# A change to a kernel

A Trainium2 kernel in raw Bass. Each change is traced through the code before it is run; then its result is given, and at the end why.

## The inputs

From the reference program:

~~~python
D_MODEL = 1024
BATCH = 1
SEQ = 512
DEPTH = 2
CHUNK = 64
N_MEM = 256
HEAD_DIM = 64
N_HEADS = D_MODEL // HEAD_DIM
DECAY_LORA = 64
AAA_LORA = 64
GATE_LORA = 128
GN_EPS = 64e-5
N_MIX = 6
SB_BLOCK = 128
X_HEADS = 4
X_HEAD_DIM = D_MODEL // X_HEADS
N_GROUPS = 4
EXPERTS_PER_GROUP = 8
TOP_K = 2
D_EXPERT = 256
NORM_EPS = 1e-6
N_RWKV = (DEPTH + 1) // 2
N_SB = DEPTH // 2
kernel_name = "rwkv7_stickbreak_memx_hmoe_trunk"
_drawn_inputs = setup_inputs
def setup_inputs(seed: int = 0) -> dict:
    key = jax.random.key(seed)
    ks = iter(jax.random.split(key, 48))
    f32 = jnp.float32
    C, H, N = D_MODEL, N_HEADS, HEAD_DIM
    G, E, F = N_GROUPS, EXPERTS_PER_GROUP, D_EXPERT
    def nrm(shape, scale):
        return jax.random.normal(next(ks), shape, f32) * scale
    def gain(shape):
        return 1.0 + nrm(shape, 0.02)
    return {
        "x": nrm((BATCH, SEQ, C), 1.0),
        "mem": nrm((BATCH, N_MEM, C), 1.0),
        "norm_mix": gain((DEPTH, C)),
        "norm_cross": gain((DEPTH, C)),
        "norm_ffn": gain((DEPTH, C)),
        "norm_mem": gain((C,)),
        "norm_final": gain((C,)),
        "rw_mix": jax.random.uniform(next(ks), (N_RWKV, N_MIX, C), f32),
        "rw_wr": nrm((N_RWKV, C, C), C ** -0.5),
        "rw_wk": nrm((N_RWKV, C, C), C ** -0.5),
        "rw_wv": nrm((N_RWKV, C, C), C ** -0.5),
        "rw_w0": jax.random.uniform(next(ks), (N_RWKV, C), f32, -2.5, 1.0),
        "rw_w1": nrm((N_RWKV, C, DECAY_LORA), C ** -0.5),
        "rw_w2": nrm((N_RWKV, DECAY_LORA, C), 0.5 * DECAY_LORA ** -0.5),
        "rw_a0": nrm((N_RWKV, C), 0.5),
        "rw_a1": nrm((N_RWKV, C, AAA_LORA), C ** -0.5),
        "rw_a2": nrm((N_RWKV, AAA_LORA, C), 0.5 * AAA_LORA ** -0.5),
        "rw_g1": nrm((N_RWKV, C, GATE_LORA), C ** -0.5),
        "rw_g2": nrm((N_RWKV, GATE_LORA, C), GATE_LORA ** -0.5),
        "rw_kk": 1.0 + nrm((N_RWKV, C), 0.1),
        "rw_ka": 1.0 + nrm((N_RWKV, C), 0.1),
        "rw_rk": nrm((N_RWKV, H, N), 0.1),
        "rw_lnx_w": gain((N_RWKV, C)),
        "rw_lnx_b": nrm((N_RWKV, C), 0.02),
        "rw_wo": nrm((N_RWKV, C, C), C ** -0.5),
        "sb_wqkv": nrm((N_SB, C, 3 * C), C ** -0.5),
        "sb_wo": nrm((N_SB, C, C), C ** -0.5),
        "xa_wq": nrm((DEPTH, C, C), C ** -0.5),
        "xa_wkv": nrm((C, 2 * C), C ** -0.5),
        "xa_wo": nrm((DEPTH, C, C), C ** -0.5),
        "moe_wg": nrm((DEPTH, C, G), C ** -0.5),
        "moe_bg": nrm((DEPTH, G), 0.01),
        "moe_we": nrm((DEPTH, C, G * E), C ** -0.5),
        "moe_be": nrm((DEPTH, G * E), 0.01),
        "moe_w1": nrm((DEPTH, G, E, C, F), C ** -0.5),
        "moe_w3": nrm((DEPTH, G, E, C, F), C ** -0.5),
        "moe_w2": nrm((DEPTH, G, E, F, C), F ** -0.5),
    }
def setup_inputs(seed=0):
    import zlib
    import numpy as np
    out = dict(_drawn_inputs(seed))
    spreads = {}
    factors = {'norm_cross': 5.488, 'norm_final': 7.486, 'moe_bg': 3.335, 'moe_be': 4.36}
    for name, (base, spread) in spreads.items():
        noise = np.random.default_rng([zlib.crc32(name.encode()), seed]).standard_normal(out[name].shape)
        drawn = base * np.exp(spread * noise) if base else spread * noise
        out[name] = __import__('jax').numpy.asarray(drawn.astype(out[name].dtype))
    for name, factor in factors.items():
        out[name] = (out[name] * factor).astype(out[name].dtype)
    return out
~~~

## The kernel

This version passes the check below. Parts that the changes do not touch are left out, as marked.

~~~python
from contextlib import ExitStack
import concourse.bass as bass
from concourse import mybir
F32 = mybir.dt.float32
I32 = mybir.dt.int32
ALU = mybir.AluOpType
ACT = mybir.ActivationFunctionType
AX = mybir.AxisListType
P = 128
C = 1024
T = 512
NT = T // P
KC = C // P
NPAIR = KC
HD = 64
CH = 64
NCH = T // CH
# ... lines 18 to 22 left out
F = 256
# ... lines 24 to 33 left out
PLAN = [
    ("w1", 1, "A"), ("a1", 1, "A"), ("g1", 1, "A"),
    ("wr", 8, "A"), ("wk", 8, "A"), ("wv", 8, "A"),
# ... lines 37 to 49 left out
UNITS = ["wr", "wr", "wk", "wk", "wv", "wv",
         "memkv", "memkv", "memkv", "memkv", "rwo", "rwo", "xq0", "xq0", "xo0", "xo0",
         "sqkv", "sqkv", "sqkv", "sqkv", "sqkv", "sqkv", "so", "so",
         "xq1", "xq1", "xo1", "xo1"]
STEPS = [("XRa", "B"), ("RbXT", "B"), ("A", "F"), ("C", "F"), ("X2T", "B"), ("R2", "B"), ("RW", "F"), ("VaT", "F"),
         ("R3", "B"), ("Q2", "F"), ("QZ", "F"), ("WV", "F"), ("RPG", "B"), ("H", "B"), ("Q4TZ2", "F"), ("Q4", "F"),
         ("BK", "F"), ("YL", "B"), ("Q8", "F"), ("Z3", "F"), ("Z4", "F")]
STEP_NO = {}
for _it in range(-1, NPAIR):
    for _name, _part in STEPS:
# ... lines 60 to 70 stand in the diff
        for _name, _part in _order:
            _j = _it + 1 if _part == "F" else _it
            if 0 <= _j < NPAIR:
                _numbers[_name, _j] = len(_numbers) + 1
def banks_of(it):
    return (3, 1, 2, 0) if it % 2 == 0 else (0, 1, 2, 3)
def trunk(nc, A, out, scratch):
    ctx = ExitStack()
    with ctx:
# ... lines 80 to 82 left out
        def S(name):
            if name not in sems:
                sems[name] = ctx.enter_context(nc.semaphore(name))
            return sems[name]
        def gate(eng):
            eng.nop().then_inc(S("gates"), 1)
        PS = ctx.enter_context(nc.psum_tensor("PS", [P, 8, 512], F32))
# ... lines 90 to 106 left out
        def at(k1024, shape):
            n = 1
            for s in shape:
                n *= s
            o = int(k1024 * 1024)
            assert o + n <= ARENA, (o, n)
            return split(arena[:, o:o + n], shape)
# ... lines 114 to 119 left out
        K_ = at(0, [KC, T])
        R_ = at(4, [KC, T])
        V_ = at(8, [KC, T])
# ... lines 123 to 126 left out
        KK = at(12, [KC, T])
        SG = at(16, [KC, T])
        AS = at(20, [KC, T])
# ... lines 130 to 142 left out
        mU16s, mU64i, mL16s, mLoff = [masks[:, n, 0:HD] for n in (0, 1, 3, 4)]
# ... lines 144 to 156 left out
        ringW = ring[:, :, :, :].rearrange("p r k n -> p (r k n)")
        def unit(u, n, w):
            return split(ringW[:, 512 * u:512 * u + n * w], [n, w])
        NM = 2 * NT
        BT = [at(28 + 0.5 * m, [T]) for m in range(2)]
        KT = [at(29 + 0.5 * m, [T]) for m in range(2)]
        GT = at(30, [NCH, P])
        Hs = at(31, [NCH, P])
# ... lines 165 to 189 stand in the diff
        mem_rows = at(26, [M // P, C])
        mem_tn = at(14, [M // P, C])
        mem_xT = at(24, [KC, M])
        memK = at(28, [KC, M])
        memV = at(30, [M // P, C])
        def src8(w):
            return w.rearrange("(p k) n -> p k n", k=KC)
        def srcn(w):
            return w.rearrange("(k p) n -> p k n", p=P)
        def unit_source(u):
            name = UNITS[u]
            i = u - UNITS.index(name)
            if name in ("wr", "wk", "wv"):
# ... lines 203 to 260 left out
        def constants(pool):
# ... lines 262 to 284 left out
            blocks(U64s, CH)
            sel(U64s[:, :], ALU.is_gt, 0.0, 0, [[1, P]], -1)
            blocks(U64i, CH)
# ... lines 288 to 290 left out
            blocks(Loff, CH)
# ... lines 292 to 296 left out
            for k in (0, 1, 3, 4):
                pool.tensor_tensor(masks[:, k, 0:HD], masks[:, k, 0:HD], masks[:, k, HD:P], ALU.add)\
# ... lines 299 to 301 left out
            pool.tensor_tensor(masks[:, 1, HD:P], U64s[:, 0:HD], U64s[:, HD:P], ALU.add).then_inc(S("const_ready"), 1)
# ... lines 303 to 319 left out
        def norm_vec(vec, name, src, tn):
            nt = dict(NORMS)[name]
            vec.wait_ge(S("norm_squares"), TILE0[name] + nt)
            vec.tensor_scalar(rms[:, 0:nt], sumsq[:, 0:nt], 1.0 / C, EPS, ALU.mult, ALU.add)\
# ... lines 324 to 364 left out
        def project_T(pe, g0, u0, xt, n, ready, chunks=range(8)):
            for j in chunks:
# ... lines 367 to 371 left out
                for k in range(KC):
                    if j == 0:
                        ready(pe, k)
                    ins = pe.matmul(PS[:, g % NBANK, 0:n], ring[:, u % RING, k, P * (j % 4):P * (j % 4) + P],
                                    xt[:, k, 0:n], start=(k == 0), stop=(k == KC - 1))
                ins.then_inc(S("proj_filled"), 1)
        def project_tok(pe, g0, u0, xt, ready, tiles=NT):
            for half in range(2):
                unit_arrived(pe, u0 + half)
                for t in range(tiles):
                    g = g0 + tiles * half + t
                    bank_free(pe, g)
                    for k in range(KC):
                        if half == 0 and t == 0:
                            ready(pe, k)
                        ins = pe.matmul(PS[:, g % NBANK, :], xt[:, k, P * t:P * t + P],
                                        ring[:, (u0 + half) % RING, k, :], start=(k == 0), stop=(k == KC - 1))
# ... lines 389 to 392 left out
        def evac_tok(act, g0, dst, tiles=NT):
            for half in range(2):
                for t in range(tiles):
                    act.activation(dst[:, t, 512 * half:512 * half + 512], group_out(act, g0 + tiles * half + t),
                                   ACT.Copy).then_inc(S("proj_out_A"), 1)
        def add_to_h(vec, g0, ready=None):
            for half in range(2):
                for t in range(NT):
                    if ready and half == 0:
                        ready(vec, t)
                    v = h[:, t, 512 * half:512 * half + 512]
                    vec.tensor_tensor(v, v, group_out(vec, g0 + NT * half + t), ALU.add)\
                        .then_inc(S("proj_out_V"), 1)
        MIXES = [("w1", 1), ("a1", 4), ("g1", 5), ("wr", 0), ("wk", 2), ("wv", 3)]
        LORA_AT = {"w1": (0, 64), "a1": (64, 64), "g1": (128, 128)}
        def rwkv_mix_vec(vec):
# ... lines 409 to 414 left out
            for n, (name, i) in enumerate(MIXES):
# ... lines 416 to 418 left out
                for k in range(KC):
                    vec.scalar_tensor_tensor(out=xm[n % 2][:, k, :], in0=dx[:, k, :], scalar=mixT[:, i, k:k + 1],
                                             in1=xT[:, k, :], op0=ALU.mult, op1=ALU.add).then_inc(S("mixed"), 1)
        def rwkv_proj_pe(pe):
            pe.wait_ge(S("small_in"), SMALL)
            pe.transpose(PS[:, 5, 0:7 * KC], prow[:, :], ident[0:7 * KC, 0:7 * KC]).then_inc(S("prm_turned"), 1)
            for n, (name, _) in enumerate(MIXES):
# ... lines 426 to 438 left out
                elif name == "wv":
# ... lines 440 to 445 left out
        def rwkv_proj_act(act):
# ... lines 447 to 449 left out
            evac_T(act, FIRST["wr"], R_)
            evac_T(act, FIRST["wk"], K_)
            rates_act(act)
            evac_T(act, FIRST["wv"], V_, chunks=range(2))
            act.wait_ge(S("pre_norm"), KC)
            act.activation(KK[:, :, :], KK[:, :, :], ACT.Sqrt).then_inc(S("kk_root"), 1)
# ... lines 456 to 458 left out
            evac_T(act, FIRST["wv"], V_, chunks=range(2, 8))
        def prm_vec(vec):
# ... lines 461 to 463 left out
            vec.tensor_scalar(one_ka[:, :], prm[:, 3, :], -1.0, 1.0, ALU.mult, ALU.add).then_inc(S("prm_ready"), 1)
# ... lines 465 to 476 left out
        def norms_pe(pe):
            pe.wait_ge(S("pre_sig"), 2 * KC)
            for j in range(KC):
# ... lines 480 to 482 left out
                pe.matmul(PS[:, 4 + j % 4, :], hones[:, :], KK[:, j, :], start=True, stop=True)\
                    .then_inc(S("pre_summed"), 1)
        def rates_act(act):
            act.wait_ge(S("prm_ready"), 2)
            act.wait_ge(S("mixed"), KC * len(MIXES))
            for j in range(KC):
# ... lines 489 to 491 left out
                act.activation(AS[:, j, :], PS[:, 5 + 2 * (j % 2), :], ACT.Sigmoid, bias=prm[:, 1, j:j + 1])\
                    .then_inc(S("pre_sig"), 1)
            for j in range(KC):
                group_evacuated(act, FIRST["wk"] + j)
                act.activation(KK[:, j, :], K_[:, j, :], ACT.Square, scale=prm[:, 2, j:j + 1]).then_inc(S("pre_sq"), 1)
        def rwkv_pre_vec(vec):
            vec.memset(notfirst, 1.0).then_inc(S("notfirst_ready"), 1)
            vec.wait_ge(S("notfirst_ready"), 1)
            vec.memset(split(notfirst, [NCH, CH])[:, :, 0:1], 0.0).then_inc(S("notfirst_ready"), 1)
# ... lines 501 to 503 left out
            for j in range(KC):
                vec.wait_ge(S("pre_summed"), j + 1)
                vec.tensor_scalar(KK[:, j, :], PS[:, 4 + j % 4, :], 1e-24, None, ALU.max).then_inc(S("pre_norm"), 1)
            vec.wait_ge(S("kk_root"), 1)
            for j in range(KC):
                vec.reciprocal(KK[:, j, :], KK[:, j, :]).then_inc(S("kk_recip"), 1)
                vec.wait_ge(S("kk_recip"), j + 1)
                vec.scalar_tensor_tensor(out=KK[:, j, :], in0=K_[:, j, :], scalar=prm[:, 2, j:j + 1],
                                         in1=KK[:, j, :], op0=ALU.mult, op1=ALU.mult).then_inc(S("kk_ready"), 1)
        def half(hh):
            return slice(HD * hh, HD * hh + HD)
        def filled(eng, step, j):
            eng.wait_ge(S("rows0_filled"), STEP_NO[step, j] + 1)
            eng.wait_ge(S("rows1_filled"), STEP_NO[step, j] + 1)
        def moved(eng, name, j):
            eng.wait_ge(S("pair_act_out" if (name, j) in ACT_NO else "pair_vec_out"),
                        ACT_NO[name, j] if (name, j) in ACT_NO else VEC_NO[name, j])
        def two_banks(b, lo, n, w):
            return PS[:, 2 * b:2 * b + 2, lo:lo + n * w].rearrange("p k (t d) -> p k t d", t=n)
        def eight(m):
            return m.rearrange("p (k t) d -> p k t d", k=2)
        def spread(m, w):
            return m.unsqueeze(1).unsqueeze(1).to_broadcast([P, 2, NT, w])
        def sums(vec, p):
# ... lines 528 to 533 left out
            vec.tensor_tensor_scan(S_, notfirst, SG[:, p, :], 0.0, ALU.mult, ALU.add).then_inc(S("sum_ready"), 1)
            vec.wait_ge(S("sum_ready"), p + 1)
            s3 = split(S_, [NCH, CH])
            vec.tensor_tensor(split(Pe, [NCH, CH]), s3, s3[:, :, CH - 1:CH].to_broadcast([P, NCH, CH]),
                              ALU.subtract).then_inc(S("gap_after"), 1)
        def factor_b(vec, p):
            vec.wait_ge(S("k2_ready"), p + 1)
            vec.wait_ge(S("pi_ready"), p + 1)
            vec.tensor_tensor(KT[p % 2], k2, Pi, ALU.mult).then_inc(S("factors"), 1)
            vec.wait_ge(S("b_ready"), p + 1)
            vec.tensor_tensor(BT[p % 2], bb, Pi, ALU.mult).then_inc(S("factors"), 1)
        def factor_rk(vec, p):
            vec.wait_ge(S("gap_before"), p + 1)
            vec.scalar_tensor_tensor(out=SG[:, p, :], in0=R_[:, p, :], scalar=prm[:, 4, p:p + 1], in1=k2,
                                     op0=ALU.mult, op1=ALU.mult).then_inc(S("factors"), 1)
        def factor_a(vec, p):
            vec.wait_ge(S("pp_ready"), p + 1)
            vec.wait_ge(S("b_ready"), p + 1)
            vec.scalar_tensor_tensor(out=KK[:, p, :], in0=KK[:, p, :], scalar=-1.0, in1=Pp,
                                     op0=ALU.mult, op1=ALU.mult).then_inc(S("factors"), 1)
        def factor_r(vec, p):
            vec.wait_ge(S("pf_ready"), p + 1)
            vec.wait_ge(S("factors"), 5 * p + 3)
            vec.tensor_tensor(R_[:, p, :], R_[:, p, :], Pf, ALU.mult).then_inc(S("factors"), 1)
        def k2_step(act, p):
# ... lines 559 to 561 left out
            act.activation(k2, AS[:, p, :], ACT.Identity, bias=one_ka[:, p:p + 1], scale=prm[:, 3, p:p + 1])\
                .then_inc(S("k2_step"), 1)
        def exponentials(act, p):
# ... lines 565 to 571 left out
            act.activation(PC[:, p % 2, :], split(S_, [NCH, CH])[:, :, CH - 1], ACT.Exp, scale=-DECAY_C)\
# ... lines 573 to 578 left out
        def pair_pool(pool):
# ... lines 580 to 582 left out
            def gaps_and_keys(p):
# ... lines 584 to 588 left out
                pool.tensor_tensor(k2, k2, K_[:, p, :], ALU.mult).then_inc(S("k2_ready"), 1)
                pool.wait_ge(S("kk_ready"), p + 1)
                pool.wait_ge(S("b2k2_ready"), 2 * p)
                pool.tensor_tensor(bb, KK[:, p, :], AS[:, p, :], ALU.mult).then_inc(S("b_ready"), 1)
            def decays(j):
                pool.wait_ge(S("pc_ready"), j + 1)
                if j:
                    moved(pool, "gt1", j - 1)
# ... lines 597 to 599 left out
            def state_keys(p):
# ... lines 601 to 603 left out
                pool.tensor_tensor(AS[:, p, :], bb, Pe, ALU.mult).then_inc(S("b2k2_ready"), 1)
                pool.tensor_tensor(K_[:, p, :], k2, Pe, ALU.mult).then_inc(S("b2k2_ready"), 1)
# ... lines 606 to 608 left out
            pool.wait_ge(S("proj_filled"), FIRST["wv"] + 8)
            pool.tensor_copy(MI[:, :, HD:P], ident2[:, :].unsqueeze(1).to_broadcast([P, NM, HD]))\
# ... lines 611 to 619 left out
        def pair_act(act):
            def out(dst, src):
                act.activation(dst, src, ACT.Copy).then_inc(S("pair_act_out"), 1)
            for it in range(-1, NPAIR):
                W = banks_of(it)
                j, f, p = it, it + 1, it + 2
                if j >= 0:
                    filled(act, "XRa", j)
                    out(eight(XR[:, :, 0:P]), two_banks(W[0], 0, NT, P))
# ... lines 629 to 636 stand in the diff
                    out(eight(NR[:, :, HD:P]), two_banks(W[3], NT * HD, NT, HD))
                if p < NPAIR:
                    k2_step(act, p)
                if j >= 0:
                    filled(act, "R3", j)
                    out(eight(R3), two_banks(W[0], 0, NT, P))
                if f < NPAIR:
                    filled(act, "Q2", f)
                    out(eight(Q2), two_banks(W[1], 0, NT, HD))
                    filled(act, "QZ", f)
                    moved(act, "zo", f)
                    out(eight(QZ[:, :, 0:HD]), two_banks(W[2], 0, NT, P)[:, :, :, 0:HD])
                    filled(act, "WV", f)
                    out(eight(WVt), two_banks(W[3], 0, NT, HD))
                if j >= 0:
                    filled(act, "H", j)
                    if j == 0:
                        act.wait_ge(S("zeros_ready"), 3)
                    for a in range(2):
                        out(Hs.rearrange("p (t q) d -> p q t d", q=2)[half(a), :, :, half(a)],
# ... lines 657 to 670 stand in the diff
                    filled(act, "Z4", f)
                    out(eight(Z4), two_banks(W[2], 0, NT, HD))
                if j >= 0:
                    act.wait_ge(S("y_filled"), j + 1)
                    out(K_[:, j, :].rearrange("p (t q d) -> p q t d", q=2, d=HD), two_banks(W[0], 0, NT, HD))
        def pair_vec(vec):
            factor_b(vec, 0)
            factor_rk(vec, 0)
            factor_a(vec, 0)
            factor_r(vec, 0)
            eye = spread(ident2[:, :], HD)
            for it in range(-1, NPAIR):
                W = banks_of(it)
# ... lines 684 to 692 stand in the diff
                        .then_inc(S("pair_vec_out"), 1)
                    vec.tensor_tensor(eight(NR[:, :, 0:HD]), two_banks(W[3], 0, NT, HD), spread(mLoff, HD), ALU.mult)\
                        .then_inc(S("pair_vec_out"), 1)
# ... lines 696 to 701 stand in the diff
                    vec.tensor_tensor(eight(RW[f % 2]), two_banks(W[2], 0, NT, P), spread(mRW, P), ALU.mult)\
                        .then_inc(S("pair_vec_out"), 1)
                if p < NPAIR:
                    sums(vec, p)
                if f < NPAIR:
                    filled(vec, "QZ", f)
                    vec.tensor_tensor(eight(QZ[:, :, HD:P]), two_banks(W[2], 0, NT, P)[:, :, :, HD:P], eye, ALU.add)\
# ... lines 709 to 715 stand in the diff
                    if j == 0:
# ... lines 717 to 726 stand in the diff
                    if j >= 0:
                        moved(vec, "h1", j)
                        vec.wait_ge(S("state_filled"), (NCH - 2) * j + c)
                        vec.tensor_tensor(Hs[:, c, :], PS[:, 2 * W[1] + 1, P * (c % 2):P * (c % 2) + P], Hs[:, c, :], ALU.add)\
                            .then_inc(S("state_out"), 1)
                state(1)
                if p < NPAIR:
                    factor_b(vec, p)
                state(2)
                if p < NPAIR:
                    factor_rk(vec, p)
                state(3)
# ... lines 739 to 744 stand in the diff
                    vec.tensor_tensor(V_[:, f, :], V_[:, f, :], PS[:, 2 * W[1], :], ALU.mult).then_inc(S("bonus_out"), 1)
                state(5)
                if p < NPAIR:
                    factor_a(vec, p)
                state(6)
                if p < NPAIR:
                    factor_r(vec, p)
        def pair_pe(pe):
            ra = arena[:, 0:4 * 8192].rearrange("p (x y) -> p x y", y=8192)
            def quads(emit):
                for t in range(NT):
                    for r, c in ((0, 0), (1, 1), (0, 1), (1, 0)):
                        ins = emit(t, r, c)
                        if t == NT - 1 and r != c:
                            ins.then_inc(S(f"rows{r}_filled"), 1)
            def mm(out, lhs, rhs, start=True):
                return pe.matmul(out, lhs, rhs, start=start, stop=True, skip_group_check=True)
            def chunk(t, q):
                return slice(P * t + CH * q, P * t + CH * q + CH)
            def eye(r):
                return ident2[half(r), :]
            def at_chunk(m, r, n, lo=0, hi=HD):
                return m[half(r), n, lo:hi]
            group_evacuated(pe, FIRST["wv"] + 7)
            pe.wait_ge(S("pre_norm"), KC)
            pe.wait_ge(S("zeros_ready"), 3)
            for it in range(-1, NPAIR):
                W = banks_of(it)
                j, f = it, it + 1
# ... lines 774 to 779 stand in the diff
                                             at_chunk(NR, r, NT * (r ^ c) + t, 0, P)))
                    pe.wait_ge(S("bonus_out"), j + 1)
                    def rb_xt(t, r, c):
                        mm(spot(1, t, r, c, HD), at_chunk(Z4, r, NT * c + t), at_chunk(WVt, r, NT * c + t))
# ... lines 784 to 796 stand in the diff
                    quads(lambda t, r, c: mm(spot(3, t, r, c, HD), KK[half(r), f, chunk(t, r ^ c)],
                                             BT[f % 2][half(r), chunk(t, r ^ c)]))
                if closing:
                    moved(pe, "xra", j)
                    moved(pe, "xt", j)
# ... lines 802 to 821 stand in the diff
                    quads(lambda t, r, c: mm(spot(0, t, r, c, P), at_chunk(X2TI, r, NT * c + t),
                                             at_chunk(R2, r, NT * c + t, 0, P)))
                if opening:
                    quads(lambda t, r, c: mm(spot(1, t, r, c, HD), at_chunk(MI, r, NT * (r ^ c) + t),
                                             at_chunk(Md, r, NT * (r ^ c) + t)))
                    moved(pe, "rw", f)
                    quads(lambda t, r, c: mm(spot(2, t, r, c, P), at_chunk(Md, r, NT * (r ^ c) + t),
                                             at_chunk(MI, r, NT * (r ^ c) + t, 0, P)))
                    moved(pe, "at", f)
                    quads(lambda t, r, c: mm(spot(3, t, r, c, HD), at_chunk(RW[f % 2], r, NT * (r ^ c) + t, HD, P),
# ... lines 832 to 858 stand in the diff
                def state(c):
                    if closing:
                        if c == 1:
                            moved(pe, "gt1", j)
                            moved(pe, "h1", j)
                        else:
                            pe.wait_ge(S("state_out"), (NCH - 2) * j + c - 1)
                        pe.matmul(PS[:, 2 * W[1] + 1, P * (c % 2):P * (c % 2) + P], GT[:, c, :], Hs[:, c - 1, :],
                                  start=True, stop=True).then_inc(S("state_filled"), 1)
                state(1)
# ... lines 869 to 897 stand in the diff
                        .then_inc(S("bonus_filled"), 1)
                state(5)
                if opening:
                    moved(pe, "q8i", f)
                    moved(pe, "z3", f)
                    quads(lambda t, r, c: mm(spot(2, t, r, c, HD), at_chunk(Q8I, r, NT * c + t),
                                             at_chunk(Z3, r, NT * c + t)))
                state(6)
                if closing:
                    filled(pe, "YL", j)
                    for c in range(1, NCH):
                        if c == NCH - 1:
                            pe.wait_ge(S("state_out"), (NCH - 2) * j + c - 1)
                        ins = pe.matmul(PS[:, 2 * W[0] + c % 2, HD * (c // 2):HD * (c // 2) + HD], Hs[:, c - 1, :],
                                        Rpp[:, CH * c:CH * c + CH], start=False, stop=(c == NCH - 1),
# ... lines 913 to 937 left out
        def gn_vec(vec):
            for j in range(KC):
                vec.wait_ge(S("gn_summed"), j + 1)
                vec.scalar_tensor_tensor(out=YT[:, j, :], in0=PS[:, 4 + j % 2, :], scalar=-1.0 / HD, in1=YT[:, j, :],
                                         op0=ALU.mult, op1=ALU.add).then_inc(S("gn_centred"), 1)
        def post_vec(vec):
# ... lines 944 to 950 left out
            for j in range(KC):
                vec.wait_ge(st, j + 1)
                vec.tensor_scalar(YT[:, j, :], YT[:, j, :], prm[:, 5, j:j + 1], prm[:, 6, j:j + 1],
                                  ALU.mult, ALU.add).then_inc(st, 1)
            for j in range(KC):
                vec.wait_ge(st, KC + j + 1)
                vec.tensor_tensor(YT[:, j, :], YT[:, j, :], V_[:, j, :], ALU.add).then_inc(st, 1)
# ... lines 958 to 1040 left out
            def out(x):
                for v in range(2):
                    act.activation(oT[:, 2 * x + v, :], group_out(act, FIRST[f"xv{l}"] + 2 * x + v), ACT.Copy)\
                        .then_inc(S("proj_out_A"), 1)
# ... lines 1045 to 1142 left out
        def sb_act(act):
            def copy_q(j, parity):
                for a in range(2):
                    act.activation(qs[parity][a][half(a), :], qTS[half(a), j, :], ACT.Copy)\
                        .then_inc(S("sb_q_copied"), 1)
            def out(j):
                act.wait_ge(S("sb_summed"), j + 2)
                act.activation(oTS[:, j, :], PS[:, 6, :], ACT.Copy).then_inc(S("sb_oT"), 1)
# ... lines 1151 to 1168 left out
        def sb_vec(vec):
# ... lines 1170 to 1172 left out
            for parity in range(2):
                for a in range(2):
                    vec.memset(qs[parity][a][half(1 - a), :], 0.0).then_inc(S("sb_ones"), 1)
# ... lines 1176 to 1194 left out
        def sb_pe(pe):
# ... lines 1196 to 1199 left out
            def body(i, parity):
# ... lines 1201 to 1219 left out
                for s in range(NT):
                    for a in range(2):
                        ins = pe.matmul(PS[half(a), 6, P * s:T], vs[:, s, half(a)], attT[a][:, s, P * s:T],
# ... lines 1223 to 1238 left out
        w13 = [[split(slot(p, a)[:, 0:4096], [2, KC, F]) for a in range(2)] for p in range(2)]
        w2e = [[split(slot(p, a)[:, 4096:6144], [2, C]) for a in range(2)] for p in range(2)]
        w13x = [at(12 + 4 * a, [2, KC, F]) for a in range(2)]
# ... lines 1242 to 1244 left out
        sig = at(27, [F])
        hid = at(27.25, [F])
# ... lines 1247 to 1352 left out
        def moe_route_vec(vec, l):
            norm_vec(vec, f"ffn{l}", h, tnE)
            xT_evac(vec, f"ffn{l}", xTE, 1)
            step = S("route_step")
            done = [ROUTE_STEPS * l]
            def do(ins):
                ins.then_inc(step, 1)
                done[0] += 1
                vec.wait_ge(step, done[0])
# ... lines 1362 to 1369 left out
            do(vec.tensor_tensor(lg, PS[:, 4, 0:256].rearrange("p (t n) -> p t n", t=NT)[:, :, 0:G + NE],
                                 bge.unsqueeze(1).to_broadcast([P, NT, G + NE]), ALU.add))
# ... lines 1372 to 1380 left out
            do(vec.tensor_reduce(gsum, sc[:, :, 0:G], AX.X, ALU.add))
            do(vec.tensor_scalar(tmp[:, :, 0:G], mel[:, :, 0:G], -1.0, BIG, ALU.add, ALU.mult))
            for t in range(NT):
                ins = vec.tensor_tensor(mel[:, t, :].rearrange("p (g e) -> p g e", g=G),
                                        el[:, t, :].rearrange("p (g e) -> p g e", g=G),
                                        tmp[:, t, 0:G].unsqueeze(2).to_broadcast([P, G, E]), ALU.add)
                if t == NT - 1:
                    do(ins)
            for O, v, m in ((O1, v1, mel), (O2, v2, mel2)):
# ... lines 1390 to 1394 left out
                if O is O1:
                    do(vec.scalar_tensor_tensor(out=mel2, in0=O1, scalar=-2 * BIG, in1=mel, op0=ALU.mult, op1=ALU.add))
            do(vec.memset(OO[:, NT, :], 0.0))
            do(vec.memset(cum[:, 0, :], 0.0))
            do(vec.tensor_tensor(OO[:, 0:NT, :], O1, O2, ALU.add))
            for t in range(NT):
                ins = vec.tensor_tensor(cum[:, t + 1, :], cum[:, t, :], OO[:, t, :], ALU.add)
# ... lines 1402 to 1405 left out
            def of_choice(dst, m, by_tile=False):
# ... lines 1407 to 1411 left out
                do(vec.tensor_reduce(dst, tmp2, AX.X, ALU.add))
# ... lines 1413 to 1422 left out
            do(vec.tensor_reduce(ov[:, 0, :], c3[:, 0:NE, :], AX.X, ALU.add))
            do(vec.tensor_tensor_scan(ov[:, 1, :], ones[:, 0:NE], ov[:, 0, :], 0.0, ALU.mult, ALU.add))
            do(vec.tensor_tensor(ov[:, 2, :], ov[:, 1, :], ov[:, 0, :], ALU.subtract))
            do(vec.tensor_scalar(ov[:, 2, :], ov[:, 2, :], float(NE - 1), None, ALU.add))
# ... lines 1427 to 1430 left out
            do(vec.tensor_reduce(q8, c3[:, 0:8, :], AX.X, ALU.add))
            do(vec.scalar_tensor_tensor(out=s8, in0=q8, scalar=-float(BLK), in1=r8, op0=ALU.mult, op1=ALU.add))
            do(vec.tensor_tensor(b8, q8, o8, ALU.add))
            do(vec.tensor_scalar(g8, q8, 0.0, None, ALU.is_gt))
            do(vec.tensor_scalar(c8, b8, -float(NPE), None, ALU.add))
            for m, first in ((b8, e8), (c8, h8)):
                do(vec.tensor_tensor(m, m, first, ALU.subtract))
                do(vec.tensor_tensor(m, m, g8, ALU.mult))
                do(vec.tensor_tensor(m, m, first, ALU.add))
            do(vec.tensor_scalar(n8, g8, -1.0, 1.0, ALU.mult, ALU.add))
            do(vec.tensor_tensor(n8, n8, p8, ALU.mult))
            do(vec.tensor_tensor(s8, s8, n8, ALU.add))
            if l:
                vec.wait_ge(S("yg_in3"), 32)
            do(vec.scalar_tensor_tensor(out=c4[:, 9:11, :], in0=bs[:, 0:2, :], scalar=float(BLK), in1=bs[:, 2:4, :],
                                        op0=ALU.mult, op1=ALU.add))
# ... lines 1447 to 1456 left out
            vec.tensor_scalar(table[:, :], PS[:, 5, 0:NCOL], float(NO_ROW), None, ALU.add)\
# ... lines 1458 to 1460 left out
            vec.tensor_tensor(out_row[:, :], no_row, slot_row[:, :], ALU.add).then_inc(S("out_rows_known"), 1)
# ... lines 1462 to 1464 left out
            do(vec.tensor_reduce(overf[:, 0:16], c4_, AX.X, ALU.add))
# ... lines 1466 to 1469 left out
            do(vec.tensor_scalar(den, ed, 1.0, None, ALU.add))
# ... lines 1471 to 1475 left out
        def moe_rows_out(sp, l):
            for t in range(NT):
                sp.wait_ge(S("norm_rows"), TILE0[f"ffn{l}"] + t + 1)
                sp.dma_start(scratch["rows"][P * t:P * t + P, :], tnE[:, t, :]).then_inc(S("rows_out"), 16)
# ... lines 1480 to 1524 left out
        def gather(pool, p, rows, index):
            return pool.indirect_dma_start(out=xg[p][0:rows, :], out_offset=None, in_=scratch["rows"],
# ... lines 1527 to 1562 left out
        def moe_combine_vec(vec, l):
            for t in range(NT):
                vec.wait_ge(S(f"yg_in{t}"), 32 * (l + 1))
                for k, w in enumerate((wA, wB)):
                    if k:
                        vec.wait_ge(S("h_half"), NT * l + t + 1)
                    vec.scalar_tensor_tensor(out=h[:, t, :], in0=yg[2 * t + k], scalar=w[:, t:t + 1], in1=h[:, t, :],
                                             op0=ALU.mult, op1=ALU.add)\
# ... lines 1571 to 1673 left out
        def moe_vec(vec, l):
            def turned(j, p):
                vec.wait_ge(S(f"xg_free{p}"), (NPE // 2 + 1) * l + j + 2)
                xgT_out(vec, l, p, P).then_inc(S("xgT_ready"), 1)
# ... lines 1678 to 1725 left out
        def further_pe(pe, l):
            st = S(f"over_step{l}")
            def step(at_step, k):
# ... lines 1729 to 1891 left out
def kernel(**inputs):
# ... lines 1893 to 1902 left out
    scratch = {
        "rows": nc.dram_tensor("normed_rows", (T, C), F32, kind="Internal").ap(),
        "blocks": nc.dram_tensor("expert_rows", (NBLK * BLK, C), F32, kind="Internal").ap(),
# ... lines 1906 to 1909 left out
~~~

## The check

Each version is built for the chip and then run in the instruction-level simulator with its race detector on. The run must end, and the outputs must be finite and agree with the reference within bounds. A version can fail by a data race, a semaphore race, a deadlock, NaN or inf, wrong values, a read of memory that it has not written, or a refusal by the build. The simulator fills memory that was never written with NaN and refuses most reads of bytes that still belong to an earlier tile.

## Change 1, to the kernel above

~~~diff
--- before.py
+++ after.py
@@ -60,11 +60,10 @@
         _j = _it + 1 if _part == "F" else _it
         if 0 <= _j < NPAIR:
             STEP_NO[_name, _j] = len(STEP_NO)
-ACT_OUTS = [("xra", "B"), ("xt", "B"), ("rb", "B"), ("r2", "B"), ("v", "F"), ("at", "F"), ("r3", "B"), ("q2", "F"),
-            ("q2t", "F"), ("wv", "F"), ("h0", "B"), ("h1", "B"), ("q4tz2", "F"), ("bk", "F"), ("z3", "F"), ("z4", "F"),
-            ("y", "B")]
-VEC_OUTS = [("rbt", "F"), ("mdt", "F"), ("md", "F"), ("nf", "F"), ("x2ti", "B"), ("rw", "F"), ("zo", "F"), ("rpp", "B"),
-            ("gt0", "B"), ("gt1", "B"), ("q4", "F"), ("q8i", "F")]
+ACT_OUTS = [("xra", "B"), ("xt", "B"), ("rb", "B"), ("v", "F"), ("at", "F"), ("r3", "B"), ("q2", "F"),
+            ("q2t", "F"), ("wv", "F"), ("h0", "B"), ("h1", "B"), ("q4t", "F"), ("bk", "F"), ("z4", "F"), ("y", "B")]
+VEC_OUTS = [("rbt", "F"), ("mdt", "F"), ("md", "F"), ("nf", "F"), ("x2ti", "B"), ("r2", "B"), ("rw", "F"), ("zo", "F"),
+            ("rpp", "B"), ("gt0", "B"), ("gt1", "B"), ("z2", "F"), ("q4", "F"), ("q8i", "F"), ("z3", "F")]
 ACT_NO, VEC_NO = {}, {}
 for _order, _numbers in ((ACT_OUTS, ACT_NO), (VEC_OUTS, VEC_NO)):
     for _it in range(-1, NPAIR):
@@ -165,25 +164,24 @@
         dPC = at(33.5, [NCH, HD])
         MI = at(24, [NM, P])
         NR = at(25, [NM, P])
-        RBT = [at(26 + 0.5 * m, [NM, HD]) for m in range(2)]
+        R2 = at(26, [NM, P])
         Md = at(27, [NM, HD])
         Z4 = at(27.5, [NM, HD])
         Q8I = Md
         RW = [unit(2 * m, NM, P) for m in range(2)]
         Vt = [unit(4 + m, NM, HD) for m in range(2)]
-        BK = unit(6, NM, P)
-        Q2 = unit(8, NM, HD)
+        RBK = [unit(6 + 3 * m, NM, 3 * HD) for m in range(2)]
+        Q2 = unit(12, NM, HD)
         Z3 = Q2
-        QZ = unit(9, NM, P)
-        Q4 = unit(11, NM, HD)
-        Q4TZ2 = unit(12, NM, P)
-        WVt = unit(14, NM, HD)
-        XR = unit(15, NM, 3 * HD)
-        R3 = unit(15, NM, P)
-        XT = unit(18, NM, HD)
-        Rpp = ringW[:, 512 * 19:512 * 20]
-        X2TI = unit(20, NM, HD)
-        R2 = unit(21, NM, P)
+        QZ = unit(13, NM, P)
+        Q4 = unit(15, NM, HD)
+        Q4TZ2 = unit(16, NM, P)
+        WVt = unit(18, NM, HD)
+        XR = unit(19, NM, 3 * HD)
+        R3 = unit(19, NM, P)
+        XT = unit(22, NM, HD)
+        X2TI = unit(23, NM, HD)
+        Rpp = ringW[:, 512 * 23:512 * 24]
         YT = at(0, [KC, T])
         Ysq = at(16, [KC, T])
         Ysd = at(20, [KC, T])
@@ -629,8 +627,6 @@
                     filled(act, "RbXT", j)
                     out(eight(XT), two_banks(W[1], NT * HD, NT, HD))
                     out(eight(XR[:, :, P:3 * HD]), two_banks(W[1], 0, NT, HD))
-                    filled(act, "R2", j)
-                    out(eight(R2), two_banks(W[1], 0, NT, P))
                 if f < NPAIR:
                     filled(act, "VaT", f)
                     out(eight(Vt[f % 2]), two_banks(W[3], 0, NT, HD))
@@ -657,14 +653,12 @@
                             two_banks(W[1], 0, NT, HD)[half(a)])
                 if f < NPAIR:
                     filled(act, "Q4TZ2", f)
-                    out(eight(Q4TZ2), two_banks(W[2], 0, NT, P))
+                    out(eight(Q4TZ2[:, :, 0:HD]), two_banks(W[2], 0, NT, P)[:, :, :, 0:HD])
                 if p < NPAIR:
                     exponentials(act, p)
                 if f < NPAIR:
                     filled(act, "BK", f)
-                    out(eight(BK), two_banks(W[3], 0, NT, P))
-                    filled(act, "Z3", f)
-                    out(eight(Z3), two_banks(W[3], 0, NT, HD))
+                    out(eight(RBK[f % 2][:, :, HD:3 * HD]), two_banks(W[3], 0, NT, P))
                 if p < NPAIR:
                     exponentials_of_gaps(act, p)
                 if f < NPAIR:
@@ -684,9 +678,10 @@
                 j, f, p = it, it + 1, it + 2
                 if f < NPAIR:
                     filled(vec, "A", f)
-                    vec.tensor_tensor(eight(RBT[f % 2]), two_banks(W[2], 0, NT, HD), spread(mU64i, HD), ALU.mult)\
+                    products = two_banks(W[2], 0, NT, P)
+                    vec.tensor_tensor(eight(RBK[f % 2][:, :, 0:HD]), products[:, :, :, 0:HD], spread(mU64i, HD), ALU.mult)\
                         .then_inc(S("pair_vec_out"), 1)
-                    vec.tensor_tensor(eight(MI[:, :, 0:HD]), two_banks(W[2], NT * HD, NT, HD), spread(mU16s, HD),
+                    vec.tensor_tensor(eight(MI[:, :, 0:HD]), products[:, :, :, HD:P], spread(mU16s, HD),
                                       ALU.mult).then_inc(S("pair_vec_out"), 1)
                     filled(vec, "C", f)
                     vec.tensor_tensor(eight(Md), two_banks(W[3], 0, NT, HD), spread(mL16s, HD), ALU.mult)\
@@ -696,6 +691,9 @@
                 if j >= 0:
                     filled(vec, "X2T", j)
                     vec.tensor_tensor(eight(X2TI), two_banks(W[0], 0, NT, HD), eye, ALU.add)\
+                        .then_inc(S("pair_vec_out"), 1)
+                    filled(vec, "R2", j)
+                    vec.tensor_tensor(eight(R2), two_banks(W[1], 0, NT, P), eight(XR[:, :, HD:3 * HD]), ALU.add)\
                         .then_inc(S("pair_vec_out"), 1)
                 if f < NPAIR:
                     filled(vec, "RW", f)
@@ -709,7 +707,8 @@
                         .then_inc(S("pair_vec_out"), 1)
                 if j >= 0:
                     filled(vec, "RPG", j)
-                    vec.tensor_tensor(Rpp.rearrange("p (t q d) -> p q t d", q=2, d=HD), two_banks(W[0], 0, NT, HD),
+                    read, decayed = [two_banks(W[0], 0, NT, P)[:, :, :, HD * m:HD * m + HD] for m in range(2)]
+                    vec.tensor_tensor(Rpp.rearrange("p (t q d) -> p q t d", q=2, d=HD), read,
                                       R_[:, j, :].rearrange("p (t q d) -> p q t d", q=2, d=HD), ALU.add)\
                         .then_inc(S("pair_vec_out"), 1)
                     vec.wait_ge(S("dpc_ready"), j + 1)
@@ -717,10 +716,13 @@
                         vec.wait_ge(S("zeros_ready"), 3)
                     for a in range(2):
                         vec.tensor_tensor(GT.rearrange("p (t q) d -> p q t d", q=2)[half(a), :, :, half(a)],
-                                          two_banks(W[0], NT * HD, NT, HD)[half(a)],
+                                          decayed[half(a)],
                                           dPC.rearrange("p (t q) d -> p q t d", q=2)[half(a)], ALU.add)\
                             .then_inc(S("pair_vec_out"), 1)
                 if f < NPAIR:
+                    filled(vec, "Q4TZ2", f)
+                    vec.tensor_tensor(eight(Q4TZ2[:, :, HD:P]), two_banks(W[2], 0, NT, P)[:, :, :, HD:P],
+                                      eight(QZ[:, :, HD:P]), ALU.add).then_inc(S("pair_vec_out"), 1)
                     filled(vec, "Q4", f)
                     vec.tensor_copy(eight(Q4), two_banks(W[3], 0, NT, HD)).then_inc(S("pair_vec_out"), 1)
                 def state(c):
@@ -739,6 +741,9 @@
                 if f < NPAIR:
                     filled(vec, "Q8", f)
                     vec.tensor_tensor(eight(Q8I), two_banks(W[2], 0, NT, HD), eye, ALU.add).then_inc(S("pair_vec_out"), 1)
+                    filled(vec, "Z3", f)
+                    vec.tensor_tensor(eight(Z3), two_banks(W[3], 0, NT, HD), eight(Q4TZ2[:, :, HD:P]), ALU.add)\
+                        .then_inc(S("pair_vec_out"), 1)
                 state(4)
                 if f < NPAIR:
                     vec.wait_ge(S("bonus_filled"), f + 1)
@@ -774,6 +779,8 @@
                 closing, opening = j >= 0, f < NPAIR
                 def spot(w, t, r, c, width, lo=0):
                     return PS[half(c), 2 * W[w] + r, lo + width * t:lo + width * t + width]
+                def turn_tile(w, r, lo, tile):
+                    return pe.transpose(PS[:, 2 * W[w] + r, lo:lo + HD], tile, eye(r))
                 if closing:
                     moved(pe, "z4", j)
                     quads(lambda t, r, c: mm(spot(0, t, r, c, P), at_chunk(Z4, r, NT * c + t),
@@ -784,13 +791,17 @@
                         return mm(spot(1, t, r, c, HD, NT * HD), at_chunk(NR, r, NT * (r ^ c) + t),
                                   at_chunk(Z4, r, NT * c + t))
                     quads(rb_xt)
+                def rk_chunk(r, t, c):
+                    lo = 4096 + 512 * f + P * t + CH * c
+                    return ra[half(r), 0:2, lo:lo + CH]
                 if opening:
                     pe.wait_ge(S("factors"), 5 * f + 5)
                     def first_products(t, r, c):
-                        mm(spot(2, t, r, c, HD), BT[f % 2][half(r), chunk(t, c)], R_[half(r), f, chunk(t, c)])
-                        q = r ^ c
-                        return mm(spot(2, t, r, c, HD, NT * HD), BT[f % 2][half(r), chunk(t, q)],
-                                  KK[half(r), f, chunk(t, q)])
+                        both = spot(2, t, r, c, P)
+                        if r == 0:
+                            return mm(both, BT[f % 2][half(r), chunk(t, c)], rk_chunk(r, t, c))
+                        mm(both[:, 0:HD], BT[f % 2][half(r), chunk(t, c)], R_[half(r), f, chunk(t, c)])
+                        return mm(both[:, HD:P], BT[f % 2][half(r), chunk(t, r ^ c)], KK[half(r), f, chunk(t, r ^ c)])
                     quads(first_products)
                     if j >= 1:
                         moved(pe, "y", j - 1)
@@ -802,20 +813,22 @@
                     quads(lambda t, r, c: mm(spot(0, t, r, c, HD), at_chunk(XR, r, NT * c + t),
                                              at_chunk(XT, r, NT * c + t)))
                     moved(pe, "rb", j)
-                    def second(t, r, c):
-                        n = NT * c + t
-                        mm(spot(1, t, r, c, P), at_chunk(XT, r, n), at_chunk(XR, r, n, HD, 3 * HD))
-                        return mm(spot(1, t, r, c, P), eye(r), at_chunk(XR, r, n, HD, 3 * HD), start=False)
-                    quads(second)
+                    quads(lambda t, r, c: mm(spot(1, t, r, c, P), at_chunk(XT, r, NT * c + t),
+                                             at_chunk(XR, r, NT * c + t, HD, 3 * HD)))
                 if opening:
                     moved(pe, "mdt", f)
-                    quads(lambda t, r, c: mm(spot(2, t, r, c, P), KT[f % 2][half(r), chunk(t, c)],
-                                             ra[half(r), 0:2, 4096 + 512 * f + P * t + CH * c:4096 + 512 * f + P * t + CH * c + CH]))
+                    quads(lambda t, r, c: mm(spot(2, t, r, c, P), KT[f % 2][half(r), chunk(t, c)], rk_chunk(r, t, c)))
                     moved(pe, "nf", f)
-                    def turned(t, r, c):
-                        mm(spot(3, t, r, c, HD), V_[half(r), f, chunk(t, c)], eye(r))
-                        return mm(spot(3, t, r, c, HD, NT * HD), KK[half(r), f, chunk(t, r ^ c)], eye(r))
-                    quads(turned)
+                    for t in range(NT):
+                        for r in range(2):
+                            turn_tile(3, r, HD * t, V_[half(r), f, P * t:P * t + P])
+                            if r == 0:
+                                ins = turn_tile(3, r, HD * (NT + t), KK[half(r), f, P * t:P * t + P])
+                            else:
+                                for c in range(2):
+                                    ins = mm(spot(3, t, r, c, HD, NT * HD), KK[half(r), f, chunk(t, 1 - c)], eye(r))
+                            if t == NT - 1:
+                                ins.then_inc(S(f"rows{r}_filled"), 1)
                 if closing:
                     moved(pe, "x2ti", j)
                     moved(pe, "r2", j)
@@ -832,27 +845,21 @@
                                              at_chunk(Vt[f % 2], r, NT * (r ^ c) + t)))
                 if closing:
                     moved(pe, "r3", j)
-                    def read_and_decay(t, r, c):
-                        w = at_chunk(R3, r, NT * (r ^ c) + t)
-                        mm(spot(0, t, r, c, HD), w, at_chunk(RBT[j % 2], r, NT * c + t))
-                        return mm(spot(0, t, r, c, HD, NT * HD), w, at_chunk(BK, r, NT * c + t))
-                    quads(read_and_decay)
+                    quads(lambda t, r, c: mm(spot(0, t, r, c, P), at_chunk(R3, r, NT * (r ^ c) + t),
+                                             at_chunk(RBK[j % 2], r, NT * c + t, 0, P)))
                     if opening:
                         moved(pe, "q2", f)
                     def state_in(t, r, c):
-                        mm(spot(1, t, r, c, HD), at_chunk(BK, r, NT * c + t), at_chunk(R3, r, NT * (r ^ c) + t, HD, P))
-                        return mm(spot(1, t, r, c, HD), at_chunk(BK, r, NT * c + t, HD, P),
+                        mm(spot(1, t, r, c, HD), at_chunk(RBK[j % 2], r, NT * c + t, HD, P), at_chunk(R3, r, NT * (r ^ c) + t, HD, P))
+                        return mm(spot(1, t, r, c, HD), at_chunk(RBK[j % 2], r, NT * c + t, P, 3 * HD),
                                   at_chunk(Vt[j % 2], r, NT * c + t), start=False)
                     quads(state_in)
                 if opening:
                     moved(pe, "q2", f)
                     moved(pe, "zo", f)
                     moved(pe, "q2t", f)
-                    def fourth(t, r, c):
-                        n = NT * c + t
-                        mm(spot(2, t, r, c, P), at_chunk(Q2, r, n), at_chunk(QZ, r, n, 0, P))
-                        return mm(spot(2, t, r, c, P)[:, HD:P], eye(r), at_chunk(QZ, r, n, HD, P), start=False)
-                    quads(fourth)
+                    quads(lambda t, r, c: mm(spot(2, t, r, c, P), at_chunk(Q2, r, NT * c + t),
+                                             at_chunk(QZ, r, NT * c + t, 0, P)))
                     moved(pe, "wv", f)
                     quads(lambda t, r, c: mm(spot(3, t, r, c, HD), at_chunk(QZ, r, NT * c + t),
                                              at_chunk(Q2, r, NT * c + t)))
@@ -869,29 +876,29 @@
                 if opening:
                     moved(pe, "q4", f)
                     pe.wait_ge(S("b2k2_ready"), 2 * f + 2)
-                    def state_keys_turned(t, r, c):
-                        mm(spot(3, t, r, c, P)[:, 0:HD], AS[half(r), f, chunk(t, c)], eye(r))
-                        return mm(spot(3, t, r, c, P)[:, HD:P], K_[half(r), f, chunk(t, c)], eye(r))
-                    quads(state_keys_turned)
+                    for t in range(NT):
+                        for r in range(2):
+                            turn_tile(3, r, P * t, AS[half(r), f, P * t:P * t + P])
+                            ins = turn_tile(3, r, P * t + HD, K_[half(r), f, P * t:P * t + P])
+                            if t == NT - 1:
+                                ins.then_inc(S(f"rows{r}_filled"), 1)
                 state(2)
                 if closing:
                     def y_local(t, r, c):
                         mm(spot(0, t, r, c, HD), at_chunk(R3, r, NT * (r ^ c) + t, HD, P),
-                           at_chunk(RBT[j % 2], r, NT * c + t), start=(t == 0))
+                           at_chunk(RBK[j % 2], r, NT * c + t), start=(t == 0))
                         return mm(spot(0, t, r, c, HD), at_chunk(Vt[j % 2], r, NT * c + t),
                                   at_chunk(RW[j % 2], r, NT * c + t), start=False)
                     quads(y_local)
                 state(3)
                 if opening:
-                    moved(pe, "q4tz2", f)
+                    moved(pe, "q4t", f)
+                    moved(pe, "z2", f)
                     quads(lambda t, r, c: mm(spot(2, t, r, c, HD), at_chunk(Q4TZ2, r, NT * c + t),
                                              at_chunk(Q4, r, NT * c + t)))
                     moved(pe, "bk", f)
-                    def third_z(t, r, c):
-                        n = NT * c + t
-                        mm(spot(3, t, r, c, HD), at_chunk(Q4, r, n), at_chunk(Q4TZ2, r, n, HD, P))
-                        return mm(spot(3, t, r, c, HD), eye(r), at_chunk(Q4TZ2, r, n, HD, P), start=False)
-                    quads(third_z)
+                    quads(lambda t, r, c: mm(spot(3, t, r, c, HD), at_chunk(Q4, r, NT * c + t),
+                                             at_chunk(Q4TZ2, r, NT * c + t, HD, P)))
                 state(4)
                 if opening:
                     pe.matmul(PS[:, 2 * W[1], :], hones[:, :], SG[:, f, :], start=True, stop=True)\
~~~

### Trace

**Step 1. The hunks in order.**
- Number tables: `r2` and `z3` move from ACT_OUTS to VEC_OUTS; `q4tz2` splits into `q4t` (scalar) and `z2` (vector).
- Buffers: R2 at 26; RBK pair replaces RBT and BK; ring units renumbered; X2TI and Rpp both on unit 23.
- `pair_act`: R2 and Z3 outputs removed; Q4TZ2 copies only columns 0:HD; BK goes to RBK columns HD:3HD.
- `pair_vec`: interleaved views of A and RPG; adds for R2, Z2 and Z3.
- `pair_pe`: identity matmuls dropped; A and RPG become width-P products; V, KK, AS and K_ are turned by `turn_tile`; waits `q4t` and `z2` replace `q4tz2`.

**Step 2. Do the number tables match the issue order?** Vector issue order per trip: rbt, mdt, md, nf, x2ti, r2, rw, zo, rpp, gt0, gt1, z2, q4, q8i, z3. VEC_OUTS has exactly this. At it=-1 only F entries exist, so rbt=1, mdt=2, md=3, nf=4, rw=5, zo=6, z2=7, q4=8, q8i=9, z3=10. At it=0, rbt of pair 1 is 11, x2ti of pair 0 is 15 and r2 is 16. At it=7 only x2ti, r2, rpp, gt0 and gt1 remain. The scalar order is xra, xt, rb, v, at, r3, q2, q2t, wv, h0, h1, q4t, bk, z4, y, also equal to its table. `moved` selects by membership, so moved names resolve on the right semaphore.

**Step 3. Buffer space.** R2 is 8*128=1024 elements, arena 26 to 27; Md starts at 27. RBK is 8*192=1536 elements, three units: 6-8 and 9-11. Then Q2 12, QZ 13-14, Q4 15, Q4TZ2 16-17, WVt 18, XR 19-21, XT 22, X2TI 23, ending at 12288 elements per partition. The ring's allocation is in left-out lines, but three slots of KC*512=4096 make exactly 12288.

**Step 4. Can Rpp overwrite a live X2TI?** X2TI is read by the R3 product. Rpp is written after `filled(vec, "RPG", j)`, and RPG is issued after R3 on TensorE, whose matmuls complete in program order according to the Trainium skill's tensor engine page. The next X2TI write waits for X2T of j+1, issued after the `Rpp` matmuls of pair j. Both directions are closed.

**Step 5. R3 aliases XR, which the vector engine now reads.** The new add reads `XR[:, :, HD:3 * HD]`. The scalar writer of R3 waits for filled R3, while the R3 product waits `moved(pe, "r2", j)`. Thus the vector read finishes first. The operands' writers, xra and rb, precede through `moved(pe, "rb", j)` and filled R2. One input is PSUM and one is SBUF, which is legal.

**Step 6. RBK lifetimes.** At it=0 vector writes RBK[1] for f=1 while TensorE reads RBK[0] for j=0. RBK[0] is rewritten at it=1 after filled A of f=2, issued behind the last y_local of pair 0. BK columns of pair 0 were awaited by `moved(pe, "bk", f)` in the previous trip. `state_in` shifts its slices to HD:P and P:3HD, matching the old 0:HD and HD:P. RPG's rhs 0:P is RBT followed by the first BK half, exactly the former two products.

**Step 7. First products.** `ra[:, 0:2, 4096+...]` hits offsets 4096 and 12288, which are R_ and KK. For f=0, t=0, r=0, c=1 both are at column 64, and r^c is 1, so KK's chunk is right. For r=1 the columns differ and two matmuls remain. Outputs are disjoint columns of one bank with no accumulation between them, so the bit clearing by `start=True` does no harm. `products` is cut at HD in agreement.

**Step 8. Transposes.** A `V_` tile is 64 partitions by 128 tokens; the output is 128 partitions by 64 columns, token i landing on half i//64. That equals chunk(t, c) on half(c). KK with r=0 is likewise; r=1 retains swapped halves through `chunk(t, 1 - c)`. AS and K_ use P*t and P*t+HD, equal to the old offsets. Each row r has its own bank 2W+r. One increment per row semaphore per step remains, so STEP_NO still matches. All are fp32, so the narrow transpose rule does not apply.

**Step 9. Are the dropped identity adds replaced?** R2 adds XR columns, Z2 adds `QZ[:, :, HD:P]`, Z3 adds `Q4TZ2[:, :, HD:P]`. These equal the operands of the removed matmuls. Z3 shares unit 12 with Q2, whose last reader, Q4, is issued before Z3. Values hold.

**Step 10. Deadlock.** Vector's z3 wait sits after q8i and before state(4). TensorE issues Z3 before state(4), waiting on bk. Vector meanwhile has done state(3). The scalar path reaches bk after `exponentials`, as before, and TensorE already needed bk there. R2 on vector needs only rb, which scalar produces first. No cycle among printed lines.

**Step 11. Do two engines now share a PSUM bank?** Evacuations are tested by bank pair. X2T is W[0], R2 is W[1], both by vector alone; scalar at this time takes VaT from W[3]. BK and then Z3 use W[3], separated by `moved(pe, "bk", f)`. H on W[1] is followed by vector's state only after `moved(vec, "h1", j)`.

Q4TZ2 is different. Scalar runs `filled(act, "Q4TZ2", f)` and reads `two_banks(W[2], 0, NT, P)[:, :, :, 0:HD]`. Vector runs `filled(vec, "Q4TZ2", f)` and reads `[:, :, :, HD:P]` of the same pair. At it=-1, W=(0,1,2,3), so both read banks 4 and 5 on all 128 partitions. Both wait for the same two counts, rows0_filled and rows1_filled.

**Step 12. Does another wait order them?** Vector's preceding wait at it=-1 is QZ; it issues z2 as soon as Q4TZ2 is filled. Scalar's preceding item is wv, then q4t. Neither waits for the other's number: scalar has no `moved(act, "z2", f)`, vector has no wait on `q4t`. The TensorE waits for both come later and protect only the Q8 write. In the analogous QZ split, scalar executes `moved(act, "zo", f)` although its SBUF destination is disjoint from vector's, so that wait keeps the two PSUM reads apart. The new split has no counterpart.

The Trainium skill's PSUM page says that two engines on one bank and quadrant collide even when both read and the columns are disjoint. Each access covers 512 elements per partition, and at it=-1 both can become ready off the same fill. The hazard repeats for f=0 to 7.

**Step 13. Weighing.** Values, numbering, aliases, shapes and progress all close. The one open place is the unordered pair of scalar and vector reads of W[2] at Q4TZ2, first met in the opening trip. The forecast is a PSUM bank conflict reported as a race; the doubt left is whether the detector counts two reads, which the `zo` wait suggests it does.

Verdict before the run: it fails with a data race (chance of passing: 20 in 100).

### Result

The version failed with a data race.

~~~text
PsumBankConflict: PSUM bank conflict (core 0): DVE READ(PS) and the earlier Activation READ(PS) both use PSUM bank 4, partitions 0-31, and nothing orders them: the earlier instruction is Activation instruction #74 and engine DVE is only synchronized with Activation instructions through #72.
Prior Instruction I-1799 : ACT Activation wait:S[rows1_filled]>=8 out=[dt.float32@ring_set+8192:[[12288, 128], [128, 8], [1, 64]]] in=[dt.float32@PS_set+2048:[[4096, 128], [128, 8], [1, 64]], 0, 1, 0] func=ActivationFunctionType.Copy  update:S[pair_act_out]++1
Current Instruction I-10031 : DVE TensorTensor wait:S[rows1_filled]>=8 out=[dt.float32@ring_set+8256:[[12288, 128], [128, 8], [1, 64]]] in=[dt.float32@PS_set+2112:[[4096, 128], [128, 8], [1, 64]], dt.float32@ring_set+6720:[[12288, 128], [128, 8], [1, 64]]] op=AluOpType.add  update:S[pair_vec_out]++1
~~~

## Trying a fix

Steps 11 and 12 found this. Both instructions wait for `rows1_filled` at 8, the `Q4TZ2` fill of pair 0. Activation #74, the earlier, is `q4t`; the DVE add is `z2`, synchronized only through #72. Bank 4 belongs to `W[2]`.

~~~diff
--- before.py
+++ after.py
@@ -722,4 +722,5 @@
                 if f < NPAIR:
                     filled(vec, "Q4TZ2", f)
+                    moved(vec, "q4t", f)
                     vec.tensor_tensor(eight(Q4TZ2[:, :, HD:P]), two_banks(W[2], 0, NT, P)[:, :, :, HD:P],
                                       eight(QZ[:, :, HD:P]), ALU.add).then_inc(S("pair_vec_out"), 1)
~~~

The add now starts after the `q4t` read completes, so banks 4 and 5 have one reader at a time. The added wait closes no cycle: once `Q4TZ2` is filled, TensorE has passed `zo`, `WV` and `H`, so every printed wait in front of `q4t` is already satisfiable and no count changes. The reverse order would rest also on `dpc_ready` and left-out pool lines. Remaining risk is a second fault hidden by this early one, such as in the transposes or accuracy. Chance of passing: 86 in 100.

The patched version gave wrong values.

~~~text
output 0 (1, 512, 1024): relative error 2.129e-01 (under 2e-2 is asked for); farthest at (0, 449, 944): -5.7789225578308105 for 6.249388694763184
~~~

### A second try, on top of the first

The bank conflict is gone; wrong values that it hid now show. The message names only output 0 and its error, 2.129e-01. Recounting the layout: `spot(w, t, r, c, ...)` writes `half(c)` of bank r, evacuated to block `NT * r + t`, while `at_chunk(m, r, NT * c + t)` reads `half(r)` of block `NT * c + t`. The dropped `eye(r)` matmuls therefore also swapped partition half and bank. The new `tensor_tensor` adds take `XR`, `QZ` and `Q4TZ2` at the output's own place, right only for r == c; step 9 missed this. R2, Z2 and Z3 share the slip. A repair must bring each addend across. Restoring these identity matmuls does so in PSUM; the three vector outputs then become copies, keeping numbering, banks, wide products and turned tiles.

~~~diff
--- before.py
+++ after.py
@@ -694,5 +694,5 @@
                         .then_inc(S("pair_vec_out"), 1)
                     filled(vec, "R2", j)
-                    vec.tensor_tensor(eight(R2), two_banks(W[1], 0, NT, P), eight(XR[:, :, HD:3 * HD]), ALU.add)\
+                    vec.tensor_copy(eight(R2), two_banks(W[1], 0, NT, P))\
                         .then_inc(S("pair_vec_out"), 1)
                 if f < NPAIR:
@@ -723,6 +723,6 @@
                     filled(vec, "Q4TZ2", f)
                     moved(vec, "q4t", f)
-                    vec.tensor_tensor(eight(Q4TZ2[:, :, HD:P]), two_banks(W[2], 0, NT, P)[:, :, :, HD:P],
-                                      eight(QZ[:, :, HD:P]), ALU.add).then_inc(S("pair_vec_out"), 1)
+                    vec.tensor_copy(eight(Q4TZ2[:, :, HD:P]), two_banks(W[2], 0, NT, P)[:, :, :, HD:P])\
+                        .then_inc(S("pair_vec_out"), 1)
                     filled(vec, "Q4", f)
                     vec.tensor_copy(eight(Q4), two_banks(W[3], 0, NT, HD)).then_inc(S("pair_vec_out"), 1)
@@ -744,5 +744,5 @@
                     vec.tensor_tensor(eight(Q8I), two_banks(W[2], 0, NT, HD), eye, ALU.add).then_inc(S("pair_vec_out"), 1)
                     filled(vec, "Z3", f)
-                    vec.tensor_tensor(eight(Z3), two_banks(W[3], 0, NT, HD), eight(Q4TZ2[:, :, HD:P]), ALU.add)\
+                    vec.tensor_copy(eight(Z3), two_banks(W[3], 0, NT, HD))\
                         .then_inc(S("pair_vec_out"), 1)
                 state(4)
@@ -815,6 +815,9 @@
                                              at_chunk(XT, r, NT * c + t)))
                     moved(pe, "rb", j)
-                    quads(lambda t, r, c: mm(spot(1, t, r, c, P), at_chunk(XT, r, NT * c + t),
-                                             at_chunk(XR, r, NT * c + t, HD, 3 * HD)))
+                    def second(t, r, c):
+                        n = NT * c + t
+                        mm(spot(1, t, r, c, P), at_chunk(XT, r, n), at_chunk(XR, r, n, HD, 3 * HD))
+                        return mm(spot(1, t, r, c, P), eye(r), at_chunk(XR, r, n, HD, 3 * HD), start=False)
+                    quads(second)
                 if opening:
                     moved(pe, "mdt", f)
@@ -860,6 +863,9 @@
                     moved(pe, "zo", f)
                     moved(pe, "q2t", f)
-                    quads(lambda t, r, c: mm(spot(2, t, r, c, P), at_chunk(Q2, r, NT * c + t),
-                                             at_chunk(QZ, r, NT * c + t, 0, P)))
+                    def fourth(t, r, c):
+                        n = NT * c + t
+                        mm(spot(2, t, r, c, P), at_chunk(Q2, r, n), at_chunk(QZ, r, n, 0, P))
+                        return mm(spot(2, t, r, c, P)[:, HD:P], eye(r), at_chunk(QZ, r, n, HD, P), start=False)
+                    quads(fourth)
                     moved(pe, "wv", f)
                     quads(lambda t, r, c: mm(spot(3, t, r, c, HD), at_chunk(QZ, r, NT * c + t),
@@ -899,6 +905,9 @@
                                              at_chunk(Q4, r, NT * c + t)))
                     moved(pe, "bk", f)
-                    quads(lambda t, r, c: mm(spot(3, t, r, c, HD), at_chunk(Q4, r, NT * c + t),
-                                             at_chunk(Q4TZ2, r, NT * c + t, HD, P)))
+                    def third_z(t, r, c):
+                        n = NT * c + t
+                        mm(spot(3, t, r, c, HD), at_chunk(Q4, r, n), at_chunk(Q4TZ2, r, n, HD, P))
+                        return mm(spot(3, t, r, c, HD), eye(r), at_chunk(Q4TZ2, r, n, HD, P), start=False)
+                    quads(third_z)
                 state(4)
                 if opening:
~~~

Each sum is again formed from two products of the same source tile, so halves and banks agree for all four (r, c). The accumulating matmul directly follows its `start=True` partner, before other bits in the bank are cleared. Every quad still gives one increment per row, and `r2`, `z2` and `z3` keep their vector numbers. TensorE already waits for `rb`, `zo` and `z2`. What remains is a further value slip in the turned tiles or wide products, which recount correctly. Chance of passing: 91 in 100.

The patched version passed the check.

The pass bears out the conflict's cure and, with the wrong values of the run before it, the misplaced addends; the three restored sums were not tested singly, and the patched version was not run on a chip. The patch cures both faults. It gives up the overlap of the two `Q4TZ2` reads and takes back the removal of the identity matmuls; the wide products, the turned tiles and the new buffer layout stay. The second cause's "names only output 0 and its error" is false: the message also gives the farthest element and its two values. The reverse order, which rests on left-out pool lines, was not run.

## Why change 1 failed

Two faults stood in the change. For the first, the rule goes by bank and partitions, not by columns, as the first message and the Trainium skill's PSUM page state. Before the change scalar alone copied the whole `Q4TZ2` product, so no second reader needed a wait.

For the second, the new adds read each SBUF operand at the output's own partition and block, while a matmul through `eye(r)` carries `half(r)`, block `NT * c + t`, to `half(c)`, bank r. Such an add gives the same sum only where both places are the same or hold the same values. `X2TI` and `Q8I` may add `eye` on the vector engine, because `spread(ident2[:, :], HD)` puts the same identity at every place. `XR`, `QZ` and `Q4TZ2` are no such constants, and the identity matmuls had placed them.

A chip would be harmed too if the reads overlap: the same page measured ScalarE-read against VectorE-read on one bank and quadrant as `PSUM_COLLISION`, mostly with wrong data. This kernel on a chip: not run.

The trace in hindsight. Steps 11 and 12 decided the first failure. Step 12 has a false phrase: the TensorE waits "protect only the Q8 write". `q4t` and `z2` also guard TensorE's reads of Q4TZ2 in the Q8 and Z3 products. The finding does not depend on it. Step 1 is too wide in its last line: for `r == 1`, A stays two products and KK is still turned by `mm`, as steps 7 and 8 say.

The doubt in step 13, whether two reads count, is settled by the first message.

Step 9 missed the second fault: "These equal the operands of the removed matmuls" holds for the names of the tensors, not for the places read, so "Values hold" and the values that step 13 calls closed are wrong. The bank conflict stopped the first run before any value was compared.

Step 3 rested on the left-out ring allocation; the partition step of 12288 in the first message confirms its size.

To carry over. Where two engines access one PSUM bank and quadrant, as when the evacuation of one product is split between ScalarE and VectorE, look for a wait that orders the two accesses, even if both only read and their columns are disjoint. When an elementwise add replaces an identity matmul, check also that the matmul did not move its operand to another partition or block.
